# A change to a kernel

A Trainium2 kernel in raw Bass. Each change is traced through the code before it is run; then its result is given, and at the end why.

## The inputs

From the reference program:

~~~python
D_MODEL = 1024
BATCH = 1
SEQ = 256
DEPTH = 1
CHUNK = 64
ATTN_HEADS = 8
ATTN_KV_HEADS = 2
HEAD_DIM = 64
ATTN_WIDTH = ATTN_HEADS * HEAD_DIM
KV_WIDTH = ATTN_KV_HEADS * HEAD_DIM
ATTN_SCALE = HEAD_DIM ** -0.5
IDX_HEADS = 4
IDX_DIM = 64
IDX_ROPE_DIM = 32
IDX_SCALE = (IDX_HEADS ** -0.5) * (IDX_DIM ** -0.5)
IDX_TOPK_MAX = 256
QUERY_BLOCK = 128
POOL_GROUPS = 4
POOL_WINDOWS = (2, 4, 8, 16)
POOL_WIDTH = 512
POOL_GROUP_DIM = POOL_WIDTH // POOL_GROUPS
N_EXPERTS = 32
TOP_K = 4
EXPERT_DIM = D_MODEL
SWIGLU_ALPHA = 1.702
SWIGLU_LIMIT = 7.0
EXPERT_BLOCK = 256
ROPE_THETA = 10000.0
NORM_EPS = 1e-6
IN_SPLITS = (ATTN_WIDTH, KV_WIDTH, KV_WIDTH, IDX_HEADS * IDX_DIM, IDX_DIM, IDX_HEADS, POOL_WIDTH, D_MODEL, D_MODEL)
IN_WIDTH = ATTN_WIDTH + 2 * KV_WIDTH + IDX_HEADS * IDX_DIM + IDX_DIM + IDX_HEADS + POOL_WIDTH + 2 * D_MODEL
kernel_name = "hybrid_dsa_pool_moe_block"
_drawn_inputs = setup_inputs
def setup_inputs(seed: int = 0) -> dict:
    key = jax.random.key(seed)
    ks = jax.random.split(key, 24)
    L = DEPTH
    def normal(k, shape, scale):
        return jax.random.normal(k, shape, jnp.float32) * scale
    x = normal(ks[0], (BATCH, SEQ, D_MODEL), 1.0)
    offsets = jax.random.randint(ks[1], (BATCH, 1), 0, 16, dtype=jnp.int32) * CHUNK
    positions = jnp.arange(SEQ, dtype=jnp.int32)[None, :] + offsets
    return {
        "x": x,
        "positions": positions,
        "norm1_g": 1.0 + normal(ks[2], (L, D_MODEL), 0.05),
        "w_in": normal(ks[3], (L, D_MODEL, IN_WIDTH), D_MODEL ** -0.5),
        "q_norm_g": 1.0 + normal(ks[4], (L, HEAD_DIM), 0.05),
        "k_norm_g": 1.0 + normal(ks[5], (L, HEAD_DIM), 0.05),
        "idx_k_norm_g": 1.0 + normal(ks[6], (L, IDX_DIM), 0.05),
        "idx_k_norm_b": normal(ks[7], (L, IDX_DIM), 0.05),
        "w_branch_attn": normal(ks[8], (L, ATTN_WIDTH, D_MODEL), ATTN_WIDTH ** -0.5),
        "pool_mix_w": normal(ks[9], (L, POOL_GROUPS, POOL_GROUP_DIM, POOL_GROUP_DIM), POOL_GROUP_DIM ** -0.5),
        "pool_scale": 1.0 + normal(ks[10], (L, POOL_WIDTH), 0.05),
        "w_branch_pool": normal(ks[11], (L, POOL_WIDTH, D_MODEL), POOL_WIDTH ** -0.5),
        "w_out": normal(ks[12], (L, D_MODEL, D_MODEL), D_MODEL ** -0.5),
        "norm2_g": 1.0 + normal(ks[13], (L, D_MODEL), 0.05),
        "router_w": normal(ks[14], (L, D_MODEL, N_EXPERTS), D_MODEL ** -0.5),
        "router_b": normal(ks[15], (L, N_EXPERTS), 0.01),
        "w_gate_up": normal(ks[16], (L, N_EXPERTS, D_MODEL, 2 * EXPERT_DIM), D_MODEL ** -0.5),
        "b_gate_up": normal(ks[17], (L, N_EXPERTS, 2 * EXPERT_DIM), 0.02),
        "w_down": normal(ks[18], (L, N_EXPERTS, EXPERT_DIM, D_MODEL), EXPERT_DIM ** -0.5),
        "b_down": normal(ks[19], (L, N_EXPERTS, D_MODEL), 0.02),
    }
def setup_inputs(seed=0):
    import zlib
    import numpy as np
    out = dict(_drawn_inputs(seed))
    spreads = {}
    factors = {'q_norm_g': 2.762, 'b_gate_up': 5.549, 'b_down': 6.459}
    for name, (base, spread) in spreads.items():
        noise = np.random.default_rng([zlib.crc32(name.encode()), seed]).standard_normal(out[name].shape)
        drawn = base * np.exp(spread * noise) if base else spread * noise
        out[name] = __import__('jax').numpy.asarray(drawn.astype(out[name].dtype))
    for name, factor in factors.items():
        out[name] = (out[name] * factor).astype(out[name].dtype)
    return out
~~~

## The kernel

This version passes the check below. Parts that the changes do not touch are left out, as marked.

~~~python
import concourse.bass as bass
from concourse import mybir
from contextlib import ExitStack
P = 128
SEQ = 256
D = 1024
NB = SEQ // P
KC = D // P
HEADS, KV, HD = 8, 2, 64
IH, ID, IROPE = 4, 64, 32
CHUNK = 64
N_SEL = 64
GROUPS, PW = 4, 512
WINDOWS = (2, 4, 8, 16)
E, TOPK = 32, 4
T = 64
PAIRS = E // 2
BANK = 512
# ... lines 19 to 24 left out
K_IDENT, K_TRI, K_ONES, K_IOTA, K_INVF = 0, 128, 256, 384, 448
# ... lines 26 to 28 left out
P_G1, P_PS, P_G2 = 0, 8, 12
P_W = 20
RING = 12
EXTRA = 4
SLOTS = RING + EXTRA
PRE_UNITS = 24
# ... lines 35 to 38 left out
PAD = -3.39e38
BIG_RANK = 1.0e6
TWO_PI = 6.283185307179586
# ... lines 42 to 44 left out
    c1 = 6.28125
    c2 = float(np.float32(np.floor((TWO_PI - c1) * 2.0 ** 21) / 2.0 ** 21))
    c3 = float(np.float32(TWO_PI - c1 - c2))
    return c1, c2, c3
def block_kernel(nc, x_d, pos_d, w_in, w_a, w_b, w_out, mix_d, router_d, w_gu, w_dn, b_dn,
# ... lines 50 to 53 left out
    AX = mybir.AxisListType.X
    ctx = ExitStack()
    with ctx:
        def sb(name, width, dt=f32, parts=P):
            return ctx.enter_context(nc.sbuf_tensor(name, [parts, width], dt))
        def sem(name):
            return ctx.enter_context(nc.semaphore(name))
        def v3(ap, a):
            return ap.rearrange("p (a n) -> p a n", a=a)
# ... lines 63 to 67 left out
        cols = sb("cols", P_W)
        bgu_t = sb("bgu", E * KC * 2)
        small = sb("small", 256)
        x_t = sb("x", NB * D)
        xn_t = sb("xn", NB * D)
        hT_t = sb("hT", KC * SEQ)
# ... lines 74 to 85 left out
        rt_t = sb("rt", 2 * NB * SEQ)
        big = sb("big", 6144)
        mixw_t = sb("mixw", GROUPS * P)
        posi = sb("posi", NB, i32)
        n_t = sb("n_iter", 1, i32)
        selb, selgb, selgT = (kqT_t[:, 256 * j:256 * j + 256] for j in range(3))
        rank_t = sb("rank", NB * E)
        gat_t = sb("gates", NB * E)
        ring += [siga_t, sigp_t, qo_t, hT_t]
        ident = consts[:, K_IDENT:K_IDENT + P]
        tri = consts[:, K_TRI:K_TRI + P]
        ones = consts[:, K_ONES:K_ONES + P]
        iota = consts[:, K_IOTA:K_IOTA + T]
        invf = consts[:, K_INVF:K_INVF + 32]
        x = v3(x_t[:, :], NB)
        xn = v3(xn_t[:, :], NB)
        hT = v3(hT_t[:, :], KC)
# ... lines 103 to 113 left out
        relu = v3(big[:, 0:1024], 4)
        att = [v3(big[:, 0:1024], HEADS), v3(xn_t[:, :], HEADS)]
        PT = [big[:, 1024:2048].rearrange("p (k h q) -> p k h q", k=1, h=HEADS),
              big[:, 2048:4096].rearrange("p (k h q) -> p k h q", k=2, h=HEADS)]
        work = v3(big[:, 5632:6144], NB)
        mixedT, pooledT = v3(big[:, 0:1024], GROUPS), v3(big[:, 1024:2048], GROUPS)
# ... lines 120 to 126 stand in the diff
        actT = v3(big[:, 4096:5120], KC)
        dsb = big[:, 5120:6144]
        sg = v3(kvqi_t[:, 0:512], KC)
        up1 = v3(kvqi_t[:, 512:1024], KC)
        sel = selb[:, :].rearrange("p (b e s) -> p b e s", b=NB, e=2)
        selg = selgb[:, :].rearrange("p (b e s) -> p b e s", b=NB, e=2)
        rank, gat = v3(rank_t[:, :], NB), v3(gat_t[:, :], NB)
        bgu = bgu_t[:, :].rearrange("p (e c g) -> p e c g", e=E, c=KC)
        bd_sb = q_t[0:E, :]
        rw = v3(pool_t[:, 0:KC * E], KC)
        bank = [ctx.enter_context(nc.psum_tensor(f"bank{j}", [P, BANK], f32)) for j in range(8)]
        PAIR_BANKS = [(0, 1), (2, 3), (4, 5)]
        TB = [bank[6], bank[7]]
        unit_in = [sem(f"unit_in{s}") for s in range(SLOTS)]
        unit_used = [sem(f"unit_used{s}") for s in range(SLOTS)]
        x_in = [sem("x_in0"), sem("x_in1")]
        ident_in, cols_in, small_in, late_in = sem("ident_in"), sem("cols_in"), sem("small_in"), sem("late_in")
        rw_in, bd_in = sem("rw_in"), sem("bd_in")
        dve_step = sem("dve_step")
        xn_ready = sem("xn_ready")
        t_ready = sem("t_ready")
        t_read = [sem("t_read0"), sem("t_read1")]
        job_ready, job_read = sem("job_ready"), sem("job_read")
        ms_ready, root_ready = sem("ms_ready"), sem("root_ready")
# ... lines 151 to 156 left out
        lg_ready, ex_ready, gates_ready = sem("lg_ready"), sem("ex_ready"), sem("gates_ready")
        n_ready = sem("n_ready")
        chosen_ready = sem("chosen_ready")
        gatesT_ready, gatesT_read = sem("gatesT_ready"), sem("gatesT_read")
# ... lines 161 to 163 left out
        gu_done = [sem("guA_done"), sem("guB_done")]
        gu_copied = [[sem(f"gu{e}{h}_copied") for h in range(2)] for e in "AB"]
        clipped = sem("clipped")
        sig_ready, act_ready = sem("sig_ready"), sem("act_ready")
# ... lines 168 to 174 stand in the diff
                  (C_GA, 512), (C_GA + 512, 512), (C_GP, 512), (C_GP + 512, 512)]
        def pre_unit_src(u):
            if u < 16:
                c0, n = groups[u // 2]
# ... lines 179 to 182 left out
            return w[r:r + 2 * P, :].rearrange("(k p) n -> p k n", p=P), 2 * D
        def pair_unit_src(p, u):
            if u < 16:
                row = (2 * p + u // 8) * D + (u % 8) * P
                return w_gu[bass.ds(row, P), :]
            j = u - 16
            row = (2 * p + j % 2) * D + (j // 2) * 2 * P
# ... lines 190 to 196 stand in the diff
            eng.wait_ge(t_read[1], n // 2)
        PRE_TURNS = PRE_UNITS // RING
        block = ctx.enter_context(nc.Block())
# ... lines 200 to 208 stand in the diff
                s = u % RING
                if u >= RING:
                    sp.wait_ge(unit_used[s], u // RING)
                src, w = pre_unit_src(u)
                k = 4 if u < 16 else 2
                sp.dma_start(v3(ring[s][:, 0:w], k), src).then_inc(unit_in[s], 16)
            def pair_unit(p, v):
                s, u = v % SLOTS, v % PAIR_UNITS
# ... lines 217 to 223 stand in the diff
                    sp.wait_ge(unit_used[s], PRE_TURNS)
                elif s == RING:
                    sp.wait_ge(t_ready, TJ_M + 4)
                elif s == RING + 2:
                    sp.wait_ge(job_ready, 2 * (BJ_WA + NB))
                elif s == RING + 3:
                    sp.wait_ge(t_ready, TJ_R[1] + 1)
                pair_unit(0, s)
            sp.wait_ge(n_ready, 1)
            n = sp.value_load(n_t[0:1, 0:1], min_val=PAIRS, max_val=4 * PAIRS)
            n2 = sp.snap(n // 2)
# ... lines 235 to 239 left out
            with sp.Fori(0, n2 - 1) as it:
# ... lines 241 to 244 left out
                next_turn(after, 3 * it, 3)
            next_turn(PAIRS - 2, 3 * n2, -2)
            next_turn(PAIRS - 2, 3 * n2, -1)
            credit = sp.snap(n + 1)
            for j in range(4):
                b, h = j // 2, j % 2
                sp.wait_ge(read[f"Y{j}"], credit)
                sp.dma_start(out_d[b * P:(b + 1) * P, 512 * h:512 * h + 512], x[:, b, 512 * h:512 * h + 512]).then_inc(out_done, 16)
# ... lines 253 to 261 stand in the diff
            pool_e.wait_ge(t_ready, TJ_Q + 2)
            pool_e.dma_start(q_t[0:E, :], b_dn).then_inc(bd_in, 16)
            pool_e.wait_ge(t_ready, TJ_MIX + 2)
            pool_e.dma_start(rw, router_d.rearrange("(k p) e -> p k e", p=P)).then_inc(rw_in, 16)
        @block.scalar
        def _(act):
# ... lines 268 to 273 stand in the diff
            for s in (*gu_copied[0], act_ready):
                act.sem_inc(s, 1)
            for b in range(NB):
                act.wait_ge(x_in[b], 16)
                nc.scalar.activation(xn[:, b, :], x[:, b, :], ACT.Square, accum_out=small[:, 128 + b:129 + b]).then_inc(xn_ready, 1)
            root(128, 2, 1)
# ... lines 280 to 282 left out
            act.wait_ge(root_ready, 2)
# ... lines 284 to 289 left out
            def gate_job(j, dst, half):
                for b in range(NB):
                    act.wait_ge(job_ready, 2 * j + b + 1)
                    src = bank[PAIR_BANKS[j % 3][b]][:, :]
                    nc.scalar.activation(dst[:, b, half * 512:half * 512 + 512], src, ACT.Sigmoid,
                                         scale=small[:, 128 + b:129 + b]).then_inc(job_read, 1)
# ... lines 296 to 321 left out
            for b in range(NB):
                act.wait_ge(att_masked, b + 1)
                for h in range(HEADS):
                    nc.scalar.activation(att[b][:, h, :], att[b][:, h, :], ACT.Exp,
                                         bias=small[:, 156 + 8 * b + h:157 + 8 * b + h],
                                         accum_out=small[:, 172 + 8 * b + h:173 + 8 * b + h]).then_inc(att_exp, 1)
# ... lines 328 to 334 left out
            for b in range(NB):
                tcopy(TJ_O + b, attnT[:, :, b * P:b * P + P])
            for j in (0, 2):
                tcopy(TJ_M + j, hT[:, 0:4, (j // 2) * P:(j // 2) * P + P])
# ... lines 339 to 367 stand in the diff
                    act.wait_ge(gu_done[e], c1)
                    nc.scalar.activation(gu_sb[:, 0:512], bank[2 * e][:, :], ACT.Copy).then_inc(gu_copied[e][0], 1)
                def sigmoid(count):
                    act.wait_ge(clipped, count)
                    nc.scalar.activation(sg, gu1[:, :, 0, :], ACT.Sigmoid, scale=ALPHA).then_inc(sig_ready, 1)
                copy_gu(0)
                for h in range(2):
                    take(f"S{h}", selgT[:, h * P:h * P + P], TB[h][:, 0:P], c1)
# ... lines 376 to 382 stand in the diff
        def _(dve):
            steps = [0]
            def step(ins):
                steps[0] += 1
                ins.then_inc(dve_step, 1)
                dve.wait_ge(dve_step, steps[0])
            V = nc.vector
            def root_and_reciprocal(col, n, scale, which):
                V.tensor_scalar(small[:, col:col + n], small[:, col:col + n], scale, EPS, ALU.mult, ALU.add).then_inc(ms_ready, 1)
                dve.wait_ge(root_ready, 2 * which - 1)
                V.reciprocal(small[:, col:col + n], small[:, col:col + n]).then_inc(root_ready, 1)
                dve.wait_ge(root_ready, 2 * which)
            def gained(j, c0, b, gain):
                dve.wait_ge(t_ready, j + 1)
                g = cols[:, gain + c0:gain + c0 + 4].unsqueeze(2).to_broadcast([P, 4, P])
                V.tensor_tensor(hT[:, c0:c0 + 4, b * P:b * P + P], v3(TB[j % 2][:, :], 4), g, ALU.mult).then_inc(t_read[j % 2], 1)
# ... lines 399 to 511 left out
            for b in range(NB):
                nk = P * (b + 1)
# ... lines 514 to 523 left out
            for j in range(2):
                dve.wait_ge(t_ready, TJ_POOL + j + 1)
                V.tensor_tensor(pooledT[:, 2 * j:2 * j + 2, :], v3(TB[(TJ_POOL + j) % 2][:, :], 2),
                                cols[:, P_PS + 2 * j:P_PS + 2 * j + 2].unsqueeze(2).to_broadcast([P, 2, SEQ]),
                                ALU.mult).then_inc(t_read[(TJ_POOL + j) % 2], 1)
            dve.wait_ge(job_read, 16)
            def gated(j0, b, gate):
                j = j0 + b
                for h in range(2):
                    dve.wait_ge(job_ready, 2 * j + 1 + h)
                    V.tensor_tensor(gate[:, b, 512 * h:512 * h + 512], bank[PAIR_BANKS[j % 3][h]][:, :],
                                    gate[:, b, 512 * h:512 * h + 512], ALU.mult).then_inc(job_read, 1)
            for b in range(NB):
                gated(BJ_WA, b, siga)
            for b in range(NB):
                gated(BJ_WB, b, sigp)
                dve.wait_ge(job_read, 2 * (BJ_WB + b) + 2)
# ... lines 541 to 547 stand in the diff
                    V.tensor_tensor(x[:, b, 512 * h:512 * h + 512], bank[PAIR_BANKS[j % 3][h]][:, :],
# ... lines 549 to 569 stand in the diff
                                       in1=rows[:, R_RB:R_RB + E], op0=ALU.mult, op1=ALU.add).then_inc(t_read[j % 2], 1)
# ... lines 571 to 604 stand in the diff
                    g = cols[:, P_G2 + 4 * h:P_G2 + 4 * h + 4].unsqueeze(2).to_broadcast([P, 4, P])
                    V.tensor_tensor(xgT[:, 4 * h:4 * h + 4, :], v3(TB[h][:, :], 4), g, ALU.mult).then_inc(read[f"X{h}"], 1)
            def add_bias(b, banks, freed):
                for h in range(2):
                    dve.wait_ge(bd_ready, 2 * b + h + 1)
# ... lines 610 to 615 stand in the diff
                dve.wait_ge(d_copied[h], 1)
                dve.wait_ge(gu_copied[1][h], 1)
            n = dve.value_load(n_t[0:1, 0:1], min_val=PAIRS, max_val=4 * PAIRS)
            with dve.Fori(0, n) as it:
                c1 = dve.snap(it + 1)
                c2 = dve.snap(it + 2)
                here = dve.snap(it % PAIRS)
                after = dve.snap((it + 1) % PAIRS)
                dve.wait_ge(sel_ready, c1)
                dve.wait_ge(read["Y3"], c1)
                g = gat[:, :, bass.ds(2 * here, 2)].unsqueeze(3).to_broadcast([P, NB, 2, T])
                V.tensor_tensor(selg, sel, g, ALU.mult).then_inc(selg_ready, 1)
                rk = rank[:, :, bass.ds(2 * here, 2)]
# ... lines 629 to 635 stand in the diff
                    cnt = dve.snap(2 * it + 1 + e)
                    dve.wait_ge(gu_done[e], c1)
                    V.tensor_copy(gu_sb[:, 512:1024], bank[2 * e + 1][:, :]).then_inc(gu_copied[e][1], 1)
                    if e == 1:
                        dve.wait_ge(act_ready, dve.snap(2 * it + 2))
                    for h in range(2):
                        j = f"T{name}{h}"
                        dve.wait_ge(done[j], c1)
                        bias = bgu[:, bass.ds(2 * here + e, 1), 4 * h:4 * h + 4, :].rearrange("p e c g -> p (e c) g")
                        V.tensor_tensor(gu1[:, 4 * h:4 * h + 4, :, :], v4(TB[h][:, :], 4, 2),
                                        bias.unsqueeze(3).to_broadcast([P, 4, 2, T]), ALU.add).then_inc(read[j], 1)
# ... lines 647 to 668 left out
        def _(pe):
            MM = nc.tensor.matmul
# ... lines 671 to 673 left out
            def t_job(j):
                assert j == tj[0], (j, tj[0])
                tj[0] += 1
                if j >= 2:
                    pe.wait_ge(t_read[j % 2], j // 2)
                return TB[j % 2]
            def transposes(j, srcs):
                dst = t_job(j)
                for k, s in enumerate(srcs):
                    ins = nc.tensor.transpose(dst[:, k * P:k * P + P], s, ident)
                ins.then_inc(t_ready, 1)
            def unit(u):
                s = u % RING
                pe.wait_ge(unit_in[s], 16 * (u // RING + 1))
                return ring[s]
            def free_unit(u, ins):
                ins.then_inc(unit_used[u % RING], 1)
# ... lines 691 to 697 stand in the diff
                    u = 2 * j + half
                    w = v3(unit(u)[:, 0:4 * n], 4)
                    for b in range(NB):
                        for k in range(4):
# ... lines 702 to 707 stand in the diff
                            ins.then_inc(job_ready, 1)
# ... lines 709 to 720 stand in the diff
                        ins = MM(bank[PAIR_BANKS[j % 3][h]][:, :], lhs[:, k, b * P:b * P + P], w[:, k % 2, 512 * h:512 * h + 512],
                                 start=k == 0, stop=k == nk - 1)
                        if k == nk - 1:
                            ins.then_inc(job_ready, 1)
                    if b == NB - 1 and k % 2 == 1 and k < nk - 1:
                        free_unit(u, ins)
                if b == NB - 1:
# ... lines 728 to 739 stand in the diff
            pe.wait_ge(roped, 3)
            transposes(TJ_QI, [kvqi[:, b, 256 + P * g:256 + P * g + P] for b in range(NB) for g in range(2)])
            transposes(TJ_KI, [kidup[:, b, :] for b in range(NB)])
            short_read(pe, TJ_KI + 1)
            for b in range(NB):
                nk = P * (b + 1)
                for par in range(2):
                    dst = t_job((TJ_L0, TJ_L1)[b] + par)
                    for i in range(2):
                        h = 2 * i + par
                        r = 64 * (h % 2)
                        ins = MM(dst[:, i * nk:i * nk + nk], qiT[r:r + 64, h // 2, b * P:b * P + P], kiT_t[r:r + 64, 0:nk],
# ... lines 752 to 759 left out
            for b in range(NB):
                nk = P * (b + 1)
                per = BANK // nk
                for g in range(HEADS // per):
                    dst = t_job((TJ_S0 if b == 0 else TJ_S1) + g)
                    h0 = 4 * (g // 2) + g % 2 if b == 1 else g
                    for i in range(per):
                        h = h0 + 2 * i
                        r = 64 * (h % 2)
                        ins = MM(dst[:, i * nk:i * nk + nk], qT[r:r + 64, h // 2, b * P:b * P + P], kT[r:r + 64, h // 4, 0:nk],
# ... lines 770 to 789 left out
            for b in range(NB):
                dst = t_job(TJ_O + b)
                for kv in range(KV):
                    for par in range(2):
                        for kb in range(b + 1):
                            h0 = 4 * kv + par
                            ins = MM(dst[64 * par:64 * par + 64, kv * 2 * P:(kv + 1) * 2 * P],
# ... lines 797 to 799 left out
            for j in range(2):
                dst = t_job(TJ_POOL + j)
                for i in range(2):
                    g = 2 * j + i
                    ins = MM(dst[:, i * SEQ:(i + 1) * SEQ], mixw[:, g, :], mixedT[:, g, :], start=True, stop=True)
# ... lines 805 to 808 left out
            for b in range(NB):
                branch(b, BJ_WB, 18, 4, pooledT)
            def turn_merged(b):
                pe.wait_ge(merged_ready, b + 1)
                for g in range(2):
                    transposes(TJ_M + 2 * b + g, [siga[:, b, (4 * g + k) * P:(4 * g + k + 1) * P] for k in range(4)])
            def turn_x2(b):
                pe.wait_ge(x2_ready, b + 1)
                for g in range(2):
# ... lines 818 to 854 stand in the diff
                    ins = nc.tensor.transpose(TB[h][:, k * P:k * P + P], src[:, c * P:c * P + P], ident)
                ins.then_inc(done[f"{name}{h}"], 1)
            def bias(j):
                b, h = j // 2, j % 2
                MM(bank[4 - 2 * b + h][:, :], rt_t[0:E, 256 + b * P:256 + b * P + P], bd_sb[:, 512 * h:512 * h + 512],
                   start=True, stop=True).then_inc(bd_ready, 1)
            def pair_step(count, it, half, turns, turns_in, with_bias):
                c1 = count(2 * it + (half + 1))
                c2 = count(2 * it + (half + 2))
# ... lines 864 to 871 left out
                def gate_up(e, k):
                    s = landed(8 * e + k)
                    for h in range(2):
                        for g in range(2):
                            ins = MM(bank[2 * e + h][T * g:T * g + T, :], xgT[:, k, T * e:T * e + T],
                                     ring[s][:, D * g + 512 * h:D * g + 512 * h + 512], start=k == 0, stop=k == KC - 1)
                    ins.then_inc(unit_used[s], 1)
                for h in range(2):
                    pe.wait_ge(gu_copied[0][h], c1)
                for k in range(KC):
# ... lines 882 to 889 stand in the diff
                    pe.wait_ge(gu_copied[1][h], c1)
                for k in range(2):
                    gate_up(1, k)
                for h in range(2):
                    pe.wait_ge(read[f"Y{2 + h}"], c1)
                    pe.wait_ge(gu_copied[0][h], c2)
                    turn("TA", gu_sb, h)
                pe.wait_ge(selg_ready, c1)
                for b in range(NB):
                    pe.wait_ge(read[f"TA{b}"], c1)
                    nc.tensor.transpose(TB[b][:, 0:P], selgb[:, b * P:b * P + P], ident).then_inc(done[f"S{b}"], 1)
# ... lines 901 to 904 left out
                for h in range(2):
                    pe.wait_ge(read[f"S{h}"], c1)
                    pe.wait_ge(gu_copied[1][h], c2)
                    turn("TB", gu_sb, h)
# ... lines 909 to 918 stand in the diff
                for k2 in range(KC // 2):
                    ws = []
                    for e in range(2):
                        ws.append(landed(16 + 2 * k2 + e))
                    for k in range(2):
                        c = 2 * k2 + k
                        for h in range(2):
                            for e in range(2):
                                ins = MM(bank[4 + h][T * e:T * e + T, :], actT[:, c, T * e:T * e + T],
                                         v3(ring[ws[e]][:, :], 2)[:, k, 512 * h:512 * h + 512], start=c == 0, stop=c == KC - 1)
                                if k == 1 and h == 1:
                                    ins.then_inc(unit_used[ws[e]], 1)
                all_used(23)
                pe.sem_inc(down_done, 1)
                pe.wait_ge(d_copied[0], c2)
                pe.wait_ge(d_copied[1], c2)
                for j in range(4):
                    b, h = j // 2, j % 2
                    if b == 0:
                        pe.wait_ge(read[f"X{h}"], c2)
                    else:
                        pe.wait_ge(read[f"Y{h}"], c2)
# ... lines 941 to 960 stand in the diff
    import numpy as np
    t = np.zeros((P, K_W), np.float32)
    t[:, K_IDENT:K_IDENT + P] = np.eye(P)
    t[:, K_TRI:K_TRI + P] = np.triu(np.ones((P, P)), 1)
    t[:, K_ONES:K_ONES + P] = 1.0
    t[:, K_IOTA:K_IOTA + T] = np.arange(T)
# ... lines 967 to 975 left out
def kernel(**inputs):
# ... lines 977 to 983 left out
    cols = np.concatenate([a["norm1_g"].reshape(KC, P).T, a["pool_scale"].reshape(GROUPS, P).T,
# ... lines 985 to 1001 left out
~~~

## The check

Each version is built for the chip and then run in the instruction-level simulator with its race detector on. The run must end, and the outputs must be finite and agree with the reference within bounds. A version can fail by a data race, a semaphore race, a deadlock, NaN or inf, wrong values, a read of memory that it has not written, or a refusal by the build. The simulator fills memory that was never written with NaN and refuses most reads of bytes that still belong to an earlier tile. The race detector takes semaphore waits and drains, with what follows from them, as order. Queue order serves between TensorE's matmuls and transposes, except in the row-tile case below; on another engine it does not order a compute instruction's write after an earlier compute instruction's read, whatever the distance. It also counts as data races, when nothing orders them, two engines on one PSUM bank and 32-partition quadrant, reads included; two matmuls from different row tiles of one tiling mode into one bank and quadrant; and two Pool instructions in which different Q7 cores both read or both write the same 16 partitions, the cores being counted from each operand's start partition. A wait on an engine's compute instruction covers its earlier compute instructions. Most reads of SBUF or PSUM bytes last written under another tensor's name are refused, padding included.

## Change 1, to the kernel above

~~~diff
--- before.py
+++ after.py
@@ -120,7 +120,6 @@
         rtmp = [big[:, 1024 + 512 * j:1536 + 512 * j] for j in range(4)]
         angs = [big[:, 3072 + 64 * j:3136 + 64 * j] for j in range(6)]
         cos_t, sin_t = small[:, 0:64], small[:, 64:128]
-        xg = big[:, 0:1024]
         xgT = v3(big[:, 1024:2048], KC)
         gu_sb = big[:, 2048:3072]
         gu1 = big[:, 3072:4096].rearrange("p (c g s) -> p c g s", c=KC, g=2)
@@ -168,7 +167,7 @@
         up_ready, prod_ready = sem("up_ready"), sem("prod_ready")
         down_done = sem("down_done")
         d_copied = [sem("d_copied0"), sem("d_copied1")]
-        JOBS = ["TA0", "TA1", "S0", "S1", "G0", "G1", "TB0", "TB1", "X0", "X1", "Y0", "Y1", "Y2", "Y3"]
+        JOBS = ["TA0", "TA1", "S0", "S1", "TB0", "TB1", "X0", "X1", "Y0", "Y1", "Y2", "Y3"]
         done = {j: sem(f"{j}_done") for j in JOBS}
         read = {j: sem(f"{j}_read") for j in JOBS}
         groups = [(C_K, 512), (C_KI, 68), (C_Q, 512), (C_POOL, 512),
@@ -190,7 +189,7 @@
             return w_dn[bass.ds(row, 2 * P), :].rearrange("(k p) n -> p k n", p=P)
         (TJ_X, TJ_K, TJ_QI, TJ_KI, TJ_L0, TJ_L1, TJ_Q, TJ_MIX, TJ_POOL, TJ_S0, TJ_S1,
          TJ_P0, TJ_P1, TJ_O, TJ_M, TJ_H2, TJ_R, TJ_RANK) = (
-            0, 4, 5, 6, 7, 9, 11, 25, 29, 13, 15, 19, 21, 27, 31, (35, 37), (39, 40), 41)
+            0, 4, 5, 6, 7, 9, 11, 25, 29, 13, 15, 19, 21, 27, 31, (35, 39), (37, 41), (38, 42))
         BJ_WA, BJ_WB, BJ_WO = 8, 10, 12
         def short_read(eng, n):
             eng.wait_ge(t_read[0], (n + 1) // 2)
@@ -200,9 +199,6 @@
         @block.sync
         def _(sp):
             sp.dma_start(x[:, 0, :], x_d[0:P, :]).then_inc(x_in[0], 16)
-            sp.dma_start(ident, consts_d[:, 0:P]).then_inc(ident_in, 16)
-            sp.dma_start(cols[:, :], cols_d).then_inc(cols_in, 16)
-            sp.dma_start(x[:, 1, :], x_d[P:2 * P, :]).then_inc(x_in[1], 16)
             for s in range(RING, SLOTS):
                 sp.sem_inc(unit_in[s], 16 * PRE_TURNS)
             def pre_unit(u):
@@ -217,7 +213,9 @@
                 dst = ring[s][:, :] if u < 16 else v3(ring[s][:, :], 2)
                 src = pair_unit_src(p if v < PAIR_UNITS else p + 1, u)
                 sp.dma_start(dst, src).then_inc(unit_in[s], 16)
-            for u in range(PRE_UNITS):
+            pre_unit(0)
+            sp.dma_start(x[:, 1, :], x_d[P:2 * P, :]).then_inc(x_in[1], 16)
+            for u in range(1, PRE_UNITS):
                 pre_unit(u)
             for s in range(SLOTS):
                 if s < RING:
@@ -253,9 +251,11 @@
             sp.wait_ge(out_done, 64)
         @block.gpsimd
         def _(pool_e):
+            pool_e.wait_ge(unit_in[0], 16)
             pool_e.dma_start(consts[:, P:K_W], consts_d[:, P:K_W]).then_inc(small_in, 16)
             pool_e.dma_start(rows[:, :], rows_d.to_broadcast([P, R_W])).then_inc(small_in, 16)
             pool_e.dma_start(posi[:, :], pos_d).then_inc(small_in, 16)
+            pool_e.wait_ge(unit_in[2], 16)
             pool_e.dma_start(bands_t, bands_d).then_inc(late_in, 16)
             pool_e.dma_start(mixw, mix_d.rearrange("g c d -> c g d")).then_inc(late_in, 16)
             pool_e.dma_start(bgu_t[:, :], bgu_d).then_inc(late_in, 16)
@@ -268,6 +268,8 @@
             def root(col, n, which):
                 act.wait_ge(ms_ready, which)
                 nc.scalar.activation(small[:, col:col + n], small[:, col:col + n], ACT.Sqrt).then_inc(root_ready, 1)
+            act.dma_start(ident, consts_d[:, 0:P]).then_inc(ident_in, 16)
+            act.dma_start(cols[:, :], cols_d).then_inc(cols_in, 16)
             for j in JOBS:
                 if j.startswith("Y"):
                     act.sem_inc(read[j], 1)
@@ -339,29 +341,23 @@
             for b in range(NB):
                 act.wait_ge(x2_ready, b + 1)
                 nc.scalar.activation(xn[:, b, :], x[:, b, :], ACT.Square, accum_out=small[:, 128 + b:129 + b]).then_inc(xn_ready, 1)
-            root(128, 2, 4)
-            act.wait_ge(lg_ready, 1)
-            for b in range(NB):
+                root(128 + b, 1, 4 + b)
+                act.wait_ge(root_ready, 10 + 2 * b - 2)
+                act.wait_ge(xn_ready, NB + 2 * b + 1)
+                nc.scalar.activation(xn[:, b, :], x[:, b, :], ACT.Copy, scale=small[:, 128 + b:129 + b]).then_inc(xn_ready, 1)
+            for b in range(NB):
+                act.wait_ge(lg_ready, b + 1)
                 nc.scalar.activation(rt_t[:, 128 + 32 * b:160 + 32 * b], rt_t[:, 40 * b:40 * b + E], ACT.Exp,
                                      bias=small[:, 190 + b:191 + b]).then_inc(ex_ready, 1)
-            act.wait_ge(root_ready, 8)
-            act.wait_ge(xn_ready, 2 * NB)
-            for b in range(NB):
-                nc.scalar.activation(xn[:, b, :], x[:, b, :], ACT.Copy, scale=small[:, 128 + b:129 + b]).then_inc(xn_ready, 1)
             act.wait_ge(gatesT_ready, NB)
-            nc.scalar.activation(rt_t[0:E, 256:256 + SEQ], bank[0][0:E, 0:SEQ], ACT.Copy).then_inc(gatesT_read, 1)
+            nc.scalar.activation(rt_t[0:E, 256:256 + SEQ], bank[3][0:E, 0:SEQ], ACT.Copy).then_inc(gatesT_read, 1)
             def take(j, dst, src, count):
                 act.wait_ge(done[j], count)
                 nc.scalar.activation(dst, src, ACT.Copy).then_inc(read[j], 1)
-            def take_gather(count):
-                for h in range(2):
-                    take(f"G{h}", xg[:, h * 512:h * 512 + 512], TB[h][:, :], count)
-            take_gather(1)
             act.wait_ge(n_ready, 1)
             n = act.value_load(n_t[0:1, 0:1], min_val=PAIRS, max_val=4 * PAIRS)
             with act.Fori(0, n) as it:
                 c1 = act.snap(it + 1)
-                c2 = act.snap(it + 2)
                 c21 = act.snap(2 * it + 1)
                 c22 = act.snap(2 * it + 2)
                 def copy_gu(e):
@@ -376,7 +372,6 @@
                 sigmoid(c21)
                 copy_gu(1)
                 sigmoid(c22)
-                take_gather(c2)
                 act.wait_ge(down_done, c1)
                 nc.scalar.activation(dsb[:, 0:512], bank[4][:, :], ACT.Copy).then_inc(d_copied[0], 1)
         @block.vector
@@ -541,7 +536,16 @@
                 V.tensor_tensor(siga[:, b, :], siga[:, b, :], sigp[:, b, :], ALU.add).then_inc(merged_ready, 1)
             for j in (1, 3):
                 tcopy(TJ_M + j, hT[:, 4:8, (j // 2) * P:(j // 2) * P + P])
-            for b in range(NB):
+            lgp = v3(rt_t[:, 0:80], NB)
+            rex = v3(rt_t[:, 128:192], NB)
+            rwork = v3(rt_t[:, 512:592], NB)
+            msk = v3(rt_t[:, 640:704], NB)
+            gex = v3(rt_t[:, 704:768], NB)
+            notm = v3(rt_t[:, 768:832], NB)
+            first_cnt, first_off = rt_t[:, 832:864], rt_t[:, 864:896]
+            tops = small[:, 204:220]
+            iota4 = iota.unsqueeze(1).unsqueeze(1).to_broadcast([P, NB, 2, T])
+            def residual(b):
                 j = BJ_WO + b
                 for h in range(2):
                     dve.wait_ge(job_ready, 2 * j + 1 + h)
@@ -549,21 +553,11 @@
                                     x[:, b, 512 * h:512 * h + 512], ALU.add).then_inc(job_read, 1)
                 dve.wait_ge(job_read, 2 * j + 2)
                 dve.sem_inc(x2_ready, 1)
-                if b == 0:
-                    for g in range(2):
-                        gained(TJ_H2[0] + g, 4 * g, 0, P_G2)
-            for g in range(2):
-                gained(TJ_H2[1] + g, 4 * g, 1, P_G2)
-            dve.wait_ge(xn_ready, 2 * NB)
-            root_and_reciprocal(128, 2, 1.0 / D, 4)
-            lgp = v3(rt_t[:, 0:80], NB)
-            rex = v3(rt_t[:, 128:192], NB)
-            rwork = v3(rt_t[:, 512:592], NB)
-            msk = v3(rt_t[:, 640:704], NB)
-            gex = v3(rt_t[:, 704:768], NB)
-            step(V.memset(lgp[:, :, E:E + 8], PAD))
-            tops = small[:, 204:220]
-            for b in range(NB):
+                for g in range(2):
+                    gained(TJ_H2[b] + g, 4 * g, b, P_G2)
+            def choose(b):
+                dve.wait_ge(xn_ready, NB + 2 * b + 1)
+                root_and_reciprocal(128 + b, 1, 1.0 / D, 4 + b)
                 j = TJ_R[b]
                 dve.wait_ge(t_ready, j + 1)
                 V.scalar_tensor_tensor(out=lgp[:, b, 0:E], in0=TB[j % 2][:, 0:E], scalar=small[:, 128 + b:129 + b],
@@ -571,34 +565,46 @@
                 dve.wait_ge(t_read[j % 2], j // 2 + 1)
                 step(V.max(out=tops[:, 8 * b:8 * b + 8], in_=lgp[:, b, 0:E]))
                 step(V.memset(tops[:, 8 * b + TOPK:8 * b + 8], PAD))
-            V.tensor_scalar(small[:, 190:192], v3(tops, NB)[:, :, 0], -1.0, None, ALU.mult).then_inc(lg_ready, 1)
-            for b in range(NB):
                 step(V.match_replace(out=rwork[:, b, :], in_to_replace=tops[:, 8 * b:8 * b + 8], in_values=lgp[:, b, :], imm_value=REPL))
-            V.tensor_scalar(msk, rwork[:, :, 0:E], -3.395e38, None, ALU.is_lt).then_inc(chosen_ready, 1)
-            dve.wait_ge(chosen_ready, 1)
-            dve.wait_ge(ex_ready, 2)
-            step(V.tensor_tensor(gex, rex, msk, ALU.mult))
-            step(V.tensor_reduce(out=small[:, 220:222], in_=gex, op=ALU.add, axis=AX))
-            step(V.reciprocal(small[:, 220:222], small[:, 220:222]))
-            V.tensor_tensor(gat, gex, small[:, 220:222].unsqueeze(2).to_broadcast([P, NB, E]), ALU.mult).then_inc(gates_ready, 1)
-            notm = v3(rt_t[:, 768:832], NB)
-            step(V.tensor_scalar(notm, msk, -BIG_RANK, BIG_RANK, ALU.mult, ALU.add))
-            dve.wait_ge(t_ready, TJ_RANK + 1)
-            ranks = v3(TB[TJ_RANK % 2][:, 0:SEQ], NB)[:, :, 0:E]
-            step(V.tensor_tensor(rank, ranks, notm, ALU.add))
-            iota4 = iota.unsqueeze(1).unsqueeze(1).to_broadcast([P, NB, 2, T])
+                V.tensor_scalar(msk[:, b, :], rwork[:, b, 0:E], -3.395e38, None, ALU.is_lt).then_inc(chosen_ready, 1)
+                V.tensor_scalar(small[:, 190 + b:191 + b], tops[:, 8 * b:8 * b + 1], -1.0, None, ALU.mult).then_inc(lg_ready, 1)
+                dve.wait_ge(chosen_ready, b + 1)
+            step(V.memset(lgp[:, :, E:E + 8], PAD))
+            residual(0)
+            choose(0)
+            step(V.tensor_scalar(notm[:, 0, :], msk[:, 0, :], -BIG_RANK, BIG_RANK, ALU.mult, ALU.add))
+            j = TJ_RANK[0]
+            dve.wait_ge(t_ready, j + 1)
+            V.tensor_tensor(rank[:, 0, :], TB[j % 2][:, 0:E], notm[:, 0, :], ALU.add)
+            V.tensor_copy(first_cnt, TB[j % 2][:, P:P + E])
+            V.tensor_scalar(first_off, TB[j % 2][:, P:P + E], BIG_RANK, None, ALU.add).then_inc(t_read[j % 2], 1)
+            dve.wait_ge(t_read[j % 2], j // 2 + 1)
+            residual(1)
+            choose(1)
+            step(V.scalar_tensor_tensor(out=notm[:, 1, :], in0=msk[:, 1, :], scalar=-BIG_RANK, in1=first_off, op0=ALU.mult, op1=ALU.add))
+            j = TJ_RANK[1]
+            dve.wait_ge(t_ready, j + 1)
+            step(V.tensor_tensor(rank[:, 1, :], TB[j % 2][:, 0:E], notm[:, 1, :], ALU.add))
             def make_sel(p):
                 r = rank[:, :, bass.ds(2 * p, 2)].unsqueeze(3).to_broadcast([P, NB, 2, T])
                 V.tensor_tensor(sel, iota4, r, ALU.is_equal).then_inc(sel_ready, 1)
             make_sel(0)
-            V.tensor_reduce(out=small[:, 222:223], in_=TB[TJ_RANK % 2][:, SEQ:SEQ + E], op=ALU.max, axis=AX).then_inc(t_read[TJ_RANK % 2], 1)
-            dve.wait_ge(t_read[TJ_RANK % 2], TJ_RANK // 2 + 1)
+            V.tensor_tensor(first_cnt, TB[j % 2][:, P:P + E], first_cnt, ALU.add).then_inc(t_read[j % 2], 1)
+            dve.wait_ge(t_read[j % 2], j // 2 + 1)
             cnt = small[:, 222:223]
+            step(V.tensor_reduce(out=cnt, in_=first_cnt, op=ALU.max, axis=AX))
             step(V.tensor_scalar(small[:, 223:224], cnt, float(T), None, ALU.is_gt))
             for r in (2, 3):
                 step(V.scalar_tensor_tensor(out=small[:, 223:224], in0=cnt, scalar=float(r * T), in1=small[:, 223:224], op0=ALU.is_gt, op1=ALU.add))
             V.tensor_scalar(n_t[:, :], small[:, 223:224], float(PAIRS), float(PAIRS), ALU.mult, ALU.add).then_inc(n_ready, 1)
             dve.wait_ge(n_ready, 1)
+            def make_gates():
+                dve.wait_ge(ex_ready, 2)
+                step(V.tensor_tensor(gex, rex, msk, ALU.mult))
+                step(V.tensor_reduce(out=small[:, 220:222], in_=gex, op=ALU.add, axis=AX))
+                step(V.reciprocal(small[:, 220:222], small[:, 220:222]))
+                V.tensor_tensor(gat, gex, small[:, 220:222].unsqueeze(2).to_broadcast([P, NB, E]), ALU.mult).then_inc(gates_ready, 1)
+                dve.wait_ge(gates_ready, 1)
             def take_xgT(count):
                 for h in range(2):
                     dve.wait_ge(done[f"X{h}"], count)
@@ -610,6 +616,7 @@
                     V.tensor_tensor(x[:, b, 512 * h:512 * h + 512], banks[h][:, :],
                                     x[:, b, 512 * h:512 * h + 512], ALU.add).then_inc(freed[h], 1)
             take_xgT(1)
+            make_gates()
             add_bias(0, bank[4:6], d_copied)
             add_bias(1, bank[2:4], gu_copied[1])
             for h in range(2):
@@ -629,7 +636,7 @@
                 V.tensor_scalar(rk, rk, float(T), None, ALU.subtract).then_inc(rank_down, 1)
                 dve.wait_ge(selg_ready, c1)
                 dve.wait_ge(rank_down, c1)
-                dve.wait_ge(done["G1"], c1)
+                dve.wait_ge(done["X1"], c1)
                 make_sel(after)
                 def swiglu(e):
                     name = "AB"[e]
@@ -691,7 +698,7 @@
             def free_banks(j):
                 if j >= 3:
                     pe.wait_ge(job_read, 2 * (j - 2))
-            def projection(j):
+            def projection(j, between=None):
                 free_banks(j)
                 n = groups[j][1]
                 for half in range(2):
@@ -702,6 +709,10 @@
                             kc = 4 * half + k
                             ins = MM(bank[PAIR_BANKS[j % 3][b]][:, 0:n], hT[:, kc, b * P:b * P + P], w[:, k, :],
                                      start=kc == 0, stop=kc == KC - 1)
+                            if between is not None and (half, b, k) == (0, 0, 1):
+                                between()
+                        if between is not None and (half, b) == (0, 0):
+                            short_read(pe, TJ_X + 4)
                         if half == 0 and b == 1:
                             free_unit(u, ins)
                         if half == 1:
@@ -709,12 +720,13 @@
                     if half == 1:
                         pe.wait_ge(job_ready, 2 * j + 2)
                         pe.sem_inc(unit_used[u % RING], 1)
-            def branch(b, j0, u0, nk, lhs, between=None):
+            def branch(b, j0, u0, nk, lhs, between=()):
                 j = j0 + b
                 free_banks(j)
                 for k in range(nk):
-                    if between is not None and k == nk // 2:
-                        between()
+                    for at, call in between:
+                        if k == at:
+                            call()
                     u = u0 + k // 2
                     w = v3(unit(u)[:, :], 2)
                     for h in range(2):
@@ -728,12 +740,14 @@
                     pe.wait_ge(job_ready, 2 * (j0 + NB))
                     pe.sem_inc(unit_used[(u0 + nk // 2 - 1) % RING], 1)
             pe.wait_ge(ident_in, 16)
-            for b in range(NB):
+            def turn_x(b):
                 pe.wait_ge(x_in[b], 16)
                 for g in range(2):
                     transposes(TJ_X + 2 * b + g, [x[:, b, (4 * g + k) * P:(4 * g + k + 1) * P] for k in range(4)])
-            short_read(pe, TJ_X + 4)
-            for j in range(4):
+            turn_x(0)
+            short_read(pe, TJ_X + 2)
+            projection(0, lambda: turn_x(1))
+            for j in range(1, 4):
                 projection(j)
             pe.wait_ge(roped, 1)
             transposes(TJ_K, [kdup[:, b, kv, :] for b in range(NB) for kv in range(KV)])
@@ -818,37 +832,38 @@
                     transposes(TJ_H2[b] + g, [x[:, b, (4 * g + k) * P:(4 * g + k + 1) * P] for k in range(4)])
             turn_merged(0)
             short_read(pe, TJ_M + 2)
-            branch(0, BJ_WO, 20, 8, hT, lambda: turn_merged(1))
-            short_read(pe, TJ_M + 4)
-            branch(1, BJ_WO, 20, 8, hT, lambda: turn_x2(0))
-            pe.wait_ge(rw_in, 16)
-            turn_x2(1)
-            for b in range(NB):
+            msk = v3(rt_t[:, 640:704], NB)
+            def router(b):
+                pe.wait_ge(rw_in, 16)
                 dst = t_job(TJ_R[b])
                 short_read(pe, TJ_H2[b] + 2)
                 for k in range(KC):
                     ins = MM(dst[:, 0:E], hT[:, k, b * P:b * P + P], rw[:, k, :], start=k == 0, stop=k == KC - 1)
                 ins.then_inc(t_ready, 1)
-            pe.wait_ge(chosen_ready, 1)
-            dst = t_job(TJ_RANK)
-            msk = v3(rt_t[:, 640:704], NB)
-            MM(dst[:, 0:E], tri, msk[:, 0, :], start=True, stop=True)
-            MM(dst[:, P:P + E], ones, msk[:, 0, :], start=True, stop=False)
-            MM(dst[:, P:P + E], tri, msk[:, 1, :], start=False, stop=True)
-            MM(dst[:, SEQ:SEQ + E], ones, msk[:, 0, :], start=True, stop=False)
-            MM(dst[:, SEQ:SEQ + E], ones, msk[:, 1, :], start=False, stop=True).then_inc(t_ready, 1)
+            def ranks(b):
+                pe.wait_ge(chosen_ready, b + 1)
+                dst = t_job(TJ_RANK[b])
+                MM(dst[:, 0:E], tri, msk[:, b, :], start=True, stop=True)
+                MM(dst[:, P:P + E], ones, msk[:, b, :], start=True, stop=True).then_inc(t_ready, 1)
+            branch(0, BJ_WO, 20, 8, hT, ((4, lambda: turn_merged(1)),))
+            short_read(pe, TJ_M + 4)
+            branch(1, BJ_WO, 20, 8, hT, ((2, lambda: turn_x2(0)), (4, lambda: router(0))))
+            ranks(0)
+            turn_x2(1)
+            router(1)
+            ranks(1)
             pe.wait_ge(job_read, 2 * (BJ_WO + NB))
-            pe.wait_ge(gates_ready, 1)
-            for b in range(NB):
-                MM(bank[0][0:E, b * P:b * P + P], gat[:, b, :], ident, start=True, stop=True).then_inc(gatesT_ready, 1)
-            short_read(pe, TJ_RANK + 1)
+            short_read(pe, TJ_RANK[1] + 1)
             pe.wait_ge(xn_ready, 3 * NB)
             def gather(count):
                 pe.wait_ge(sel_ready, count)
                 for h in range(2):
-                    for b in range(NB):
-                        ins = MM(TB[h][:, :], selb[:, b * P:b * P + P], xn[:, b, 512 * h:512 * h + 512], start=b == 0, stop=b == NB - 1)
-                    ins.then_inc(done[f"G{h}"], 1)
+                    for k in range(4):
+                        c = 4 * h + k
+                        for b in range(NB):
+                            ins = MM(TB[h][:, k * P:k * P + P], xn[:, b, c * P:c * P + P], selb[:, b * P:b * P + P],
+                                     start=b == 0, stop=b == NB - 1)
+                    ins.then_inc(done[f"X{h}"], 1)
             def turn(name, src, h):
                 for k in range(4):
                     c = 4 * h + k
@@ -882,8 +897,15 @@
                     if k % 4 == 0:
                         pe.wait_ge(read[f"X{k // 4}"], c1)
                     gate_up(0, k)
-                    if with_bias and 3 <= k < 7:
-                        bias(k - 3)
+                    if with_bias and k == 2:
+                        pe.wait_ge(gates_ready, 1)
+                        for b in range(NB):
+                            MM(bank[3][0:E, b * P:b * P + P], gat[:, b, :], ident, start=True, stop=True).then_inc(gatesT_ready, 1)
+                    if with_bias and k == 3:
+                        pe.wait_ge(gatesT_read, 1)
+                        pe.wait_ge(bd_in, 16)
+                    if with_bias and 4 <= k < 8:
+                        bias(k - 4)
                 all_used(7)
                 pe.sem_inc(gu_done[0], 1)
                 for h in range(2):
@@ -909,10 +931,6 @@
                 for h in range(2):
                     pe.wait_ge(read[f"TB{h}"], c1)
                 gather(c2)
-                for h in range(2):
-                    pe.wait_ge(read[f"G{h}"], c2)
-                for h in range(2):
-                    turn("X", xg, h)
                 pe.wait_ge(act_ready, a3)
                 pe.wait_ge(d_copied[0], c1)
                 pe.wait_ge(d_copied[1], c1)
@@ -941,20 +959,15 @@
                     MM(TB[h][:, :], selgT[:, b * P:b * P + P], dsb[:, 512 * h:512 * h + 512],
                        start=True, stop=True).then_inc(done[f"Y{j}"], 1)
             gather(1)
-            for h in range(2):
-                pe.wait_ge(read[f"G{h}"], 1)
-                turn("X", xg, h)
-            pe.wait_ge(gatesT_read, 1)
-            pe.wait_ge(bd_in, 16)
-            pe.wait_ge(n_ready, 1)
-            n = pe.value_load(n_t[0:1, 0:1], min_val=PAIRS, max_val=4 * PAIRS)
-            n2 = pe.snap(n // 2)
             def two_pairs(count, it, with_bias):
                 turns = [count(3 * it + (t + 1 + PRE_TURNS)) for t in range(3)]
                 turns_in = [count(48 * it + 16 * (t + 1 + PRE_TURNS)) for t in range(3)]
                 for half in range(2):
                     pair_step(count, it, half, turns, turns_in, with_bias and half == 0)
             two_pairs(int, 0, True)
+            pe.wait_ge(n_ready, 1)
+            n = pe.value_load(n_t[0:1, 0:1], min_val=PAIRS, max_val=4 * PAIRS)
+            n2 = pe.snap(n // 2)
             with pe.Fori(1, n2) as it:
                 two_pairs(pe.snap, it, False)
 def constant_tables():
~~~

### Trace

1. Hunks in order.
- `xg` and jobs G0 and G1 go.
- TJ_H2, TJ_R and TJ_RANK become (35,39), (37,41), (38,42).
- SP: ident and cols loads move to ACT; x block 1 follows unit 0.
- Pool waits on `unit_in[0]` and `unit_in[2]`.
- ACT: the second norm and router Exp go per block; the gatesT copy reads bank 3; `take_gather` goes.
- DVE: `residual(b)` and `choose(b)`, two rank jobs, `first_cnt` and `first_off` in rt_t 832:896, `make_gates` after `take_xgT(1)`.
- DVE loop waits `done["X1"]`.
- PE: `projection` and `branch` take insertions; `router(b)`, `ranks(b)`; `gather` yields the transposed form; gatesT moves into the first pair; the n load moves after it.

2. Job numbering. PE order: 31,32; branch 0 with 33,34; branch 1 with 35,36 at k=2 and 37 at k=4; `ranks(0)` 38; 39,40; 41; 42. The assertion on `tj[0]` holds. `t_job` waits: 37 needs t_read[1]>=18 (through job 35); 38 needs t_read[0]>=19 (through 36); 39 needs t_read[1]>=19 (37); 40 needs t_read[0]>=20 (38, given by the `first_off` instruction); 41 needs 20 (39); 42 needs 21 (40). `short_read(43)` needs 22 and 21. One increment per job gives exactly these.

3. Can the interleaving lock? DVE `residual(0)` needs job_ready 25 and 26, from branch 0, already issued. It raises x2_ready to 1; PE turns x2(0) inside branch 1; DVE gains 35 and 36; `router(0)` passes `short_read(37)`. ACT's Square raises xn_ready to 3, which `choose(0)` awaits; ACT `root` awaits ms_ready 4 from that same `choose(0)`. DVE then needs t_ready 38 (job 37) and 39 (job 38), which follow without further DVE action beyond chosen_ready 1. `residual(1)` comes next and releases `turn_x2(1)`. No cycle.

4. Norm counts. xn_ready: 2 after the first norm, then 3 (Square 0), 4 (Copy 0), 5, 6. DVE waits `NB + 2*b + 1` = 3, 5; PE waits 6. root_ready: which=4 gives 7 (ACT Sqrt), 8 (DVE reciprocal); which=5 gives 9, 10. ACT waits `10 + 2*b - 2` = 8, 10. Each matches. ACT's Copy overwrites its own Square output only after its wait on 3 or 5.

5. Is hT overwritten early? `gained(35/36)` writes block 0 while branch 1 reads block 1. Branch 0 finished before `residual(0)` passed job_ready. Block 1 is written after t_ready 40, behind branch 1. SP fills slot 15 (hT_t) after `t_ready >= TJ_R[1] + 1` = 42, which is job 41, the last router read. Slot 12 (siga_t) waits t_ready 35, the last merged transpose. Closed.

6. Router data. `choose(b)` steps through max, PAD memset and match_replace, then writes msk with chosen_ready and the negated top with lg_ready. The unstepped `lg_ready` write goes to `small[:, 190+b]`, read only by ACT behind lg_ready b+1. The PAD memset now precedes `residual(0)`. Earlier rt_t users are left out; DVE has by then waited for t_ready 35, which orders all PE work to that point and ACT through its tcopy of job 31. All eight pad columns are written before either match_replace.

7. Rank arithmetic. Block 0: tri@msk0 + notm0. Block 1: tri@msk1 + (-1e6*msk1 + 1e6 + count0), so a chosen token gets count0 + its own prefix. Values near 1e6 are exact in fp32. The total is ones@msk1 + first_cnt, then max. The old form gave the same. The two matmuls of each rank job both use start and stop, so the bits cleared over the bank harm no open sum. `first_cnt` and rank 0 are covered by the wait on the later `first_off` increment. The in-place add has identical operands, and a wait precedes the reduce.

8. New gather. Stationary `xn[:, b, c*P:...]` is [128 tokens, 128 features], moving `selb[:, b*P:...]` is [128 tokens, 128 slots]; output is features by slots, four chunks in a 512-column bank. For k=0..3 the b=0 matmul starts and b=1 completes before the next start. The Trainium skill's PSUM page says a start clears the bits of the whole bank but not data, so finished chunks stay. This equals the old gather plus transpose.

9. Who protects TB, xgT and selb? gather(1) follows `short_read(43)`, sel_ready 1 and xn_ready 6. Later gathers follow read TA/TB counts, and Y0/Y1 wait `read["X{h}"]` c2. xgT is rewritten after done X, behind this pair's gate_up(1) on PE. The tensor engine page says matmuls complete in program order. `make_sel(after)` waits `done["X1"]` c1, which is gather(c1)'s last read of selb. On trip 0 that is 1; on trip 15 it is 16. Closed.

10. gatesT in bank 3. Bank 3 last served job 13, and PE waited job_read 28. Gate-up of e=0 writes banks 0 and 1. At k=2 PE needs gates_ready, which DVE gives after `take_xgT(1)`, itself needing only gather(1). ex_ready 2 comes from ACT's Exp loop. ACT then copies to rt_t[0:32, 256:512], which no listed view overlaps. PE waits gatesT_read at k=3; bias 0..3 go at k=4..7 to banks 4,5,2,3. read X1 at k=4 was given before `make_gates`. Is any bank shared while ACT reads bank 3? PE touches only 0 and 1 until gatesT_read. gate_up(1) waits gu_copied[1], given by `add_bias(1)`.

11. add_bias writes x while ACT's Copy might still read x? bd_ready comes from PE after xn_ready 6. Ordered.

12. PE's later value load: the first pair uses `int` counts; its gather(2) needs sel_ready 2, from the DVE loop, which does not wait for PE's load. SP and ACT load n from n_ready alone. No cycle.

13. Start. Jobs 0,1, then `short_read(2)`, then projection 0. After k=1 of b=0, jobs 2,3 go to TB; after b=0, `short_read(4)` protects hT block 1 for b=1. Banks 0 and 1 hold the sums, untouched by TB. x block 1 is loaded unconditionally after unit 0.

14. Pool's `unit_in[0] >= 16`: could unit 12's increments meet it? SP issues unit 12 only after unit_used[0] 1, which PE gives after its own wait for 16. So the first 16 are always unit 0's. Slot 2 is alike. Neither load waits for Pool. ACT as issuer of a plain copy is a hardware-DGE queue, allowed.

15. Weighing: no fault stands. The riskiest access is the gatesT write to bank 3 amid the first pair, closed by `pe.wait_ge(gatesT_read, 1)` before the bias matmuls and by job_read 28 before it. Residual doubt lies in unprinted uses of rt_t and the unprinted DVE loop tail. A pass is expected.

Verdict before the run: it passes the check (chance of passing: 84 in 100).

### Result

The version passed the check. It also gave the right result on a Trainium2 chip.

## Why change 1 passed

A near version deadlocked:

~~~text
DeadlockException: Deadlock detected!
simulate(): machine quiescent with 30 timeline(s) still parked — deadlock:
  core 0 I-1183: parked on SemWait { wait: SyncWait { sync_type: semaphore, id: 194, ant_name: Some("X0_done"), wait_mode: sem_ge_imm, wait_value: Some(1), wait_reg: None }, receive_overhead_ns: 7 }
  core 0 I-1860: parked on SemWait { wait: SyncWait { sync_type: semaphore, id: 204, ant_name: Some("G0_read"), wait_mode: sem_ge_imm, wait_value: Some(1), wait_reg: None }, receive_overhead_ns: 29 }
[cut]
~~~

From that version to this one (the hunks that bear on the fault; 5 others are left out):

~~~diff
--- before.py
+++ after.py
@@ -356,13 +355,8 @@
                 act.wait_ge(done[j], count)
                 nc.scalar.activation(dst, src, ACT.Copy).then_inc(read[j], 1)
-            def take_gather(count):
-                for h in range(2):
-                    take(f"G{h}", xg[:, h * 512:h * 512 + 512], TB[h][:, :], count)
-            take_gather(1)
             act.wait_ge(n_ready, 1)
             n = act.value_load(n_t[0:1, 0:1], min_val=PAIRS, max_val=4 * PAIRS)
             with act.Fori(0, n) as it:
                 c1 = act.snap(it + 1)
-                c2 = act.snap(it + 2)
                 c21 = act.snap(2 * it + 1)
                 c22 = act.snap(2 * it + 2)
@@ -866,7 +859,10 @@
                 pe.wait_ge(sel_ready, count)
                 for h in range(2):
-                    for b in range(NB):
-                        ins = MM(TB[h][:, :], selb[:, b * P:b * P + P], xn[:, b, 512 * h:512 * h + 512], start=b == 0, stop=b == NB - 1)
-                    ins.then_inc(done[f"G{h}"], 1)
+                    for k in range(4):
+                        c = 4 * h + k
+                        for b in range(NB):
+                            ins = MM(TB[h][:, k * P:k * P + P], xn[:, b, c * P:c * P + P], selb[:, b * P:b * P + P],
+                                     start=b == 0, stop=b == NB - 1)
+                    ins.then_inc(done[f"X{h}"], 1)
             def turn(name, src, h):
                 for k in range(4):
@@ -968,7 +960,4 @@
                        start=True, stop=True).then_inc(done[f"Y{j}"], 1)
             gather(1)
-            for h in range(2):
-                pe.wait_ge(read[f"G{h}"], 1)
-                turn("X", xg, h)
             def two_pairs(count, it, with_bias):
                 turns = [count(3 * it + (t + 1 + PRE_TURNS)) for t in range(3)]
~~~

The riskiest move is the `gatesT` matmuls, shifted from before `gather(1)` into the first pair at k == 2. ACT still stops at `act.wait_ge(gatesT_ready, NB)`. Nothing that PE needs before k == 2 may therefore come from ACT's later program.

Here it does not. The new `gather` writes the transposed rows and signals `done["X0"]` and `done["X1"]`. DVE takes them in `take_xgT(1)` and then runs `make_gates()`. PE passes `read["X0"]`, reaches k == 2, passes `gates_ready` and issues the two matmuls that free ACT.

The near version kept the old form. PE waited `read["G0"]` before `turn("X", xg, h)`, and `take_gather(1)` stood on ACT behind the `gatesT_ready` wait. The cycle was between two engines: ACT needed `gatesT_ready` from PE, and PE needed `G0_read` from ACT. DVE was held behind it, since `X0_done` comes from PE after the `G0_read` wait. The message shows `X0_done` >= 1 (I-1183) and `G0_read` >= 1 (I-1860). ACT's wait is cut off from the message; its place follows from the program order.

The rule comes from the code: an engine's wait holds back everything later in its program. Before change 1 the `gatesT` matmuls preceded `gather(1)`, which protected the same ACT order. The passing version also ran right on the chip.

The trace in hindsight. Step 10 decided it: it follows `gates_ready` back to `take_xgT(1)`, "itself needing only gather(1)", and finds ACT free to copy at k == 3.

Step 12 is false in "SP and ACT load n from n_ready alone". ACT first passes `act.wait_ge(gatesT_ready, NB)`, which needs 2 and is met only at k == 2 of PE's first pair. That wait is harmless here; in the near version, where `take_gather(1)` stood behind it, it was fatal.

Steps 6 and 10 rested partly on left-out users of `rt_t`, and step 15 on the unprinted DVE loop tail. The pass settles those doubts for the simulator, and the right result on the chip supports it.

To carry over. When a producer is moved later on one engine, list what the engine waiting for it must still do afterwards in its program, and check that the moved producer's new predecessors need none of that.
